# A change to a kernel

A Trainium2 kernel in raw Bass. Each change is traced through the code before it is run; then its result is given, and at the end why.

## The inputs

From the reference program:

~~~python
D_MODEL = 1024
BATCH = 1
SEQ = 512
DEPTH = 1
CHUNK = 64
CONV_CH = 512
CONV_WIDTH = 31
HG_HEADS = 4
HG_DK = 128
HG_DV = 128
HG_WIDTH = HG_HEADS * HG_DK
SB_HEADS = 8
SB_DH = 64
SB_WIDTH = SB_HEADS * SB_DH
N_BRANCH = 3
D_FF = 4 * D_MODEL
QBLK = 128
EPS = 1e-6
IN_SIZES = (CONV_CH, CONV_CH, HG_WIDTH, HG_WIDTH, HG_HEADS * HG_DV, HG_HEADS * HG_DV,
            SB_WIDTH, SB_WIDTH, SB_WIDTH, N_BRANCH * D_MODEL)
D_IN = int(sum(IN_SIZES))
SPLIT_IDX = [int(v) for v in np.cumsum(IN_SIZES)[:-1]]
_first_inputs = first_inputs
_narrow_inputs = first_inputs
DEPTH_2 = 2
N_HEADS = 8
HEAD_DIM = 128
D_ATTN = N_HEADS * HEAD_DIM
Q_BLOCK = 128
FORGET_BIAS = 2.0
D_RNN = D_MODEL
N_RNN_BLOCKS = 16
RNN_BLOCK = D_RNN // N_RNN_BLOCKS
CONV_WIDTH_2 = 4
LRU_C = 8.0
D_FF_2 = 2816
NORM_EPS = 1e-6
N_IN = 3 * D_ATTN + N_HEADS + 2 * D_RNN + 2 * D_MODEL
_drawn_inputs = setup_inputs
def setup_inputs(seed=0):
    out = dict(first_inputs(seed))
    for name, value in second_inputs(seed + 1).items():
        if name != "x":
            out[name + "_2"] = value
    return out
def setup_inputs(seed=0):
    import zlib
    import numpy as np
    out = dict(_drawn_inputs(seed))
    spreads = {}
    factors = {'gate_b': 4.997,
     'conv_ln_b': 3.172,
     'sb_qn_g': 4.384,
     'sb_kn_g': 3.059,
     'ffn1_norm_2': 4.953,
     'mix_norm_2': 4.656,
     'q_norm_2': 8.0,
     'k_norm_2': 8.0,
     'conv_b_2': 2.959,
     'lru_b_a_2': 8.0,
     'lru_b_x_2': 8.0,
     'ffn2_norm_2': 5.709}
    for name, (base, spread) in spreads.items():
        noise = np.random.default_rng([zlib.crc32(name.encode()), seed]).standard_normal(out[name].shape)
        drawn = base * np.exp(spread * noise) if base else spread * noise
        out[name] = __import__('jax').numpy.asarray(drawn.astype(out[name].dtype))
    for name, factor in factors.items():
        out[name] = (out[name] * factor).astype(out[name].dtype)
    return out
~~~

## The kernel

This version passes the check below. Parts that the changes do not touch are left out, as marked.

~~~python
from contextlib import ExitStack, contextmanager
import concourse.bass as bass
from concourse import mybir
F32 = mybir.dt.float32
F32R = mybir.dt.float32r
I8 = mybir.dt.int8
ALU = mybir.AluOpType
ACT = mybir.ActivationFunctionType
AX_X = mybir.AxisListType.X
P = 128
S = 512
D = 1024
KT = D // P
TT = S // P
RING = 3
WIDE = 4
MODS = 6 * KT
MOD_RING = 8
MOD_FIRST = 2 * KT
MOD_STEP = 4
CONV_CH = 512
CT = CONV_CH // P
TAPS = 31
PAD = TAPS - 1
HG_HEADS = 4
SB_HEADS = 8
SB_DH = 64
MLP_CHUNKS = 4 * D // (2 * P)
LAYERS = 2
HEADS = 8
LOW = 32
F_ROWS = LOW + HEADS
TAPS_2 = 4
FFN_CHUNKS = 2816 // (2 * P)
LRU_C = 8.0
EPS = 1e-6
NEG = -1e30
# ... lines 38 to 44 stand in the diff
for _name, _n in (("mod_b", MODS), ("norm1_g", KT), ("gate_b", 3 * KT), ("conv_w", TAPS * CT), ("conv_b", CT),
                  ("ln_g", CT), ("ln_b", CT), ("lb", HG_HEADS), ("hg_g", 1), ("sbq_g", 1), ("sbk_g", 1), ("norm2_g", KT)):
    PAR1[_name] = (sum(n for _, n in PAR1.values()), _n)
N_PAR1 = sum(n for _, n in PAR1.values())
PAR2 = {}
for _name, _n in (("ffn1_g", KT), ("mix_g", KT), ("ffn2_g", KT), ("b_q", KT), ("b_k", KT), ("b_v", KT), ("b_f", 1), ("b_xr", KT),
                  ("b_gr", KT), ("b_ga", KT), ("b_gn", KT), ("q_g", 1), ("k_g", 1), ("conv_w", TAPS_2 * KT), ("conv_b", KT),
                  ("b_a", KT), ("b_x", KT), ("lam", KT)):
    PAR2[_name] = (sum(n for _, n in PAR2.values()), _n)
N_PAR2 = sum(n for _, n in PAR2.values())
class Count:
    def __init__(self):
        self.n = 0
        self.turns = []
        self.ring = 2
        self.shift = 0
    def at(self, more=0):
        value = self.n + more
        for register, per in self.turns:
            value = register * per + value
        return value
    def widen(self):
        self.ring, self.shift = WIDE, (2 - self.n) % WIDE
    def quarter(self, more):
        value = 16 * ((self.n + more) // RING + 1)
        for register, per in self.turns:
            value = register * (16 * per // RING) + value
        return value
class Counts:
    def __init__(self):
        self.a = Count()
        self.act = Count()
        self.arg = Count()
        self.aux = Count()
        self.conv = Count()
        self.cum = Count()
        self.decay = Count()
        self.dve = Count()
        self.exp = Count()
        self.f = Count()
# ... lines 85 to 122 left out
def loop(eng, trips, counts, **per):
    before = {k: v.n for k, v in counts.named.items()}
    with eng.Fori(0, trips) as i:
# ... lines 126 to 137 left out
def build(nc, x_t, c_row, par1, par2, lru, mod_w, first, stream, out_t):
    with ExitStack() as ctx:
# ... lines 140 to 144 left out
        raw = sb("raw", [P, RING, D])
        w_hi = sb("w_hi", [P, RING, D], F32R)
        w_lo = sb("w_lo", [P, RING, D], F32R)
# ... lines 148 to 156 left out
        before = sb("before", [P, P])
# ... lines 158 to 198 left out
        U0, C0 = 0, CT * (PAD + S)
        D0 = C0 + CT * S
        Q0 = D0 + 16 * S
        assert Q0 + 3 * S <= N0
        conv_in, conv_out = area(U0, CT, PAD + S), xres[:, CT:2 * CT, :]
        hg_q, hg_k, hg_v, hg_g = (area(D0 + i * 4 * S, 4, S) for i in range(4))
        mod_stage, c_line = area(U0, MOD_RING, D), area(U0 + MOD_RING * D, D)[0:1, :]
        c_act = ps[:, 5:7, :].rearrange("p b s -> p (b s)")
        first_sq = area(U0 + (MOD_RING + 1) * D, KT, S)
        assert U0 + (MOD_RING + 1) * D + KT * S <= N0
        first_w = area(ARENA - BRANCH, FIRST, D)
# ... lines 210 to 230 left out
        late_stage, c_late = [area(D0 + 13 * S, D), area(N0 + S, D)], area(Q0, D)
        def spare_square(n):
            if n == 3 * HG_HEADS + CT - 1:
                return sq_sum
            return xres[:, (0 if n < CT + 2 else 6) + n % 2, :]
# ... lines 236 to 270 left out
        raw_loaded = [sem(f"raw_loaded{i}") for i in range(RING)]
        mod_used, mod_ready, c_ready, consts_ready = sem("mod_used"), sem("mod_ready"), sem("c_ready"), sem("consts_ready")
        hi_ready, lo_ready = sem("hi_ready"), sem("lo_ready")
        tiles_done, act_evacuated, dve_evacuated, aux_evacuated = (
            sem("tiles_done"), sem("act_evacuated"), sem("dve_evacuated"), sem("aux_evacuated"))
        tile_scaled = sem("tile_scaled")
        sq_ready, x_sq_ready, x_sq_added = sem("sq_ready"), sem("x_sq_ready"), sem("x_sq_added")
        square_full, square_split = sem("square_full"), sem("square_split")
        stat_done, rt_ready, normalised = sem("stat_done"), sem("rt_ready"), sem("normalised")
        t_ready, op_rounded, op_ready, hidden_ready = sem("t_ready"), sem("op_rounded"), sem("op_ready"), sem("hidden_ready")
        conv_ready, mean_done, centred = sem("conv_ready"), sem("mean_done"), sem("centred")
        gelu_ready, lru_scanned = sem("gelu_ready"), sem("lru_scanned")
        keep_asked, keep_ready, log_asked, log_ready = sem("keep_asked"), sem("keep_ready"), sem("log_asked"), sem("log_ready")
        decay_asked, decay_ready, level_ready, level_done, level_merged, head_done = (
            sem("decay_asked"), sem("decay_ready"), sem("level_ready"), sem("level_done"), sem("level_merged"), sem("head_done"))
        z_done, log1p_ready, sp_ready, arg_done, diag_ready, a_ready, sigmoid_ready = (
            sem("z_done"), sem("log1p_ready"), sem("sp_ready"), sem("arg_done"), sem("diag_ready"), sem("a_ready"),
            sem("sigmoid_ready"))
        spl_logged, spl_ready = (
            sem("spl_logged"), sem("spl_ready"))
        f_asked, f_logged, cum_ready = (
            sem("f_asked"), sem("f_logged"), sem("cum_ready"))
        gates_done, lru_ready, root_asked, root_ready = sem("gates_done"), sem("lru_ready"), sem("root_asked"), sem("root_ready")
        halves_turned = sem("halves_turned")
        scores_done, max_ready, exp_ready, probs_ready, turned, turned_copied = (
            sem("scores_done"), sem("max_ready"), sem("exp_ready"), sem("probs_ready"), sem("turned"), sem("turned_copied"))
        block = ctx.enter_context(nc.Block())
        @block.sync
        def _(sp):
            def load_x(i):
                sp.dma_start(xres[:, 2 * i:2 * i + 2, :], x_t[:, 2 * i:2 * i + 2, :]).then_inc(x_part_loaded[i], 16)
            sp.dma_start(c_line, c_row).then_inc(c_loaded, 16)
            load_x(0)
            load_x(1)
            sp.dma_start(params[:, 0:N_PAR1], par1).then_inc(par_loaded, 16)
            load_x(2)
            load_x(3)
            def load_mod(n):
                if n >= MOD_RING:
                    sp.wait_ge(mod_used, n + 1 - MOD_RING)
                sp.dma_start(mod_stage[:, n % MOD_RING, :], mod_w[n // 2 if n % 2 else KT + n // 2]).then_inc(mod_loaded[n % MOD_RING], 16)
            def load_raw(s):
# ... lines 313 to 325 stand in the diff
                    sp.dma_start(raw[:, s, :], stream[bass.ds(i * RING + s, 1)].rearrange("o p n -> p (o n)")
                                 ).then_inc(raw_loaded[s], 16)
            for m in range(KT):
                sp.wait_ge(dve_evacuated, V_TILES - KT + m + 1)
                sp.dma_start(out_t[:, m, :], xres[:, m, :]).then_inc(out_stored, 16)
            for s in range(RING):
                sp.wait_ge(raw_loaded[s], 16 * (UNITS // RING + 1))
            sp.wait_ge(out_stored, 16 * KT)
        @block.gpsimd
        def _(pool):
            pool.memset(ones[:, :], 1.0)
            pool.memset(cols[:, :], 0.0)
            pool.drain()
            pool.memset(eps_col, EPS)
            pool.memset(one_col, 1.0)
            pool.drain()
            pool.memset(cols[:, 127:128], 0.0).then_inc(consts_ready, 1)
            pool.memset(neg_tri_made, -1.0)
            pool.memset(before[:, :], 1.0)
            for t in (ident, hide_ge, hide_gt, pair_ones):
                pool.memset(t[:, :], 0.0)
            pool.memset(masks[:, :, :], 0)
            pool.memset(reset64, 1.0)
            pool.drain()
            pool.memset(reset64.rearrange("p (c t) -> p c t", t=64)[:, :, 0:1], 0.0)
            pool.drain()
            pool.memset(pair_ones[0:64, 0:64], 1.0)
            pool.drain()
            pool.memset(pair_ones[64:128, 64:128], 1.0)
            pool.drain()
            pool.affine_select(out=ident[:, :], in_=ident[:, :], compare_op=ALU.not_equal, fill=1.0, base=0,
                               pattern=[[-1, P]], channel_multiplier=1)
            pool.affine_select(out=neg_tri_made, in_=neg_tri_made, compare_op=ALU.is_ge, fill=0.0, base=0,
                               pattern=[[-1, P]], channel_multiplier=1)
            pool.affine_select(out=hide_gt[:, :], in_=hide_gt[:, :], compare_op=ALU.is_ge, fill=NEG, base=0,
                               pattern=[[-1, P]], channel_multiplier=1)
            pool.affine_select(out=before[:, :], in_=before[:, :], compare_op=ALU.is_gt, fill=0.0, base=0,
                               pattern=[[1, P]], channel_multiplier=-1)
            pool.affine_select(out=hide_ge[:, :], in_=hide_ge[:, :], compare_op=ALU.is_gt, fill=NEG, base=0,
                               pattern=[[1, P]], channel_multiplier=-1)
            pool.affine_select(out=masks[:, 7, :], in_=masks[:, 7, :], compare_op=ALU.not_equal, fill=1.0, base=0,
                               pattern=[[-1, P]], channel_multiplier=1)
            pool.drain()
            pool.wait_ge(first_rt, 1)
            for k in range(KT):
                pool.tensor_tensor(xres[:, k, :], xres[:, k, :], rt, ALU.mult).then_inc(x_scaled, 1)
            pool.memset(hg_s, 0.0)
            pool.memset(cum_split[:, :].bitcast(F32), 0.0)
            halves = [(m, masks[:, n, :].rearrange("p (b h i) -> p b h i", h=2, i=m)[:, :, 1, :]) for n, m in enumerate(LEVELS[2:])]
            for m, second in halves:
                pool.memset(second, 1)
            pool.drain()
            for m, second in halves:
                pool.affine_select(out=second, in_=second, compare_op=ALU.is_ge, fill=0.0, base=0,
                                   pattern=[[-2 * m, P // (2 * m)], [0, m]], channel_multiplier=1)
            pool.drain()
            for m, second in halves:
                pool.affine_select(out=second, in_=second, compare_op=ALU.is_ge, fill=0.0, base=m - 1,
# ... lines 384 to 396 stand in the diff
            def mm3(out, hi, lo, x_hi, x_lo, start, stop):
                pe.matmul(out, lo, x_hi, start=start, stop=False)
                pe.matmul(out, hi, x_lo, start=False, stop=False)
                return pe.matmul(out, hi, x_hi, start=False, stop=stop)
            def unit():
                pe.wait_ge(lo_ready, c.units.at(1))
                c.units.n += 1
                return (c.units.n - 1) % RING
            def bank_a():
                need(pe, act_evacuated, c.act.at(-1))
                c.act.n += 1
                return (c.act.n - 1) % 2
            def bank_v():
                need(pe, dve_evacuated, c.dve.at(1 - c.dve.ring))
                c.dve.n += 1
                return 2 + (c.dve.n - 1 + c.dve.shift) % c.dve.ring
            def tile(last):
                last.then_inc(tiles_done, 1)
                c.tiles.n += 1
            OF_A, OF_B = (a_hi, a_lo), (b_hi, b_lo)
            def project(bank, between=None, of=OF_A):
                s = unit()
                x_hi, x_lo = of
                for k in range(KT):
                    if between and k == KT // 2:
                        between()
                    w = slice(k * P, k * P + P)
                    last = mm3(ps[:, bank, :], w_hi[:, s, w], w_lo[:, s, w], x_hi[:, k, :], x_lo[:, k, :], k == 0, k == KT - 1)
                tile(last)
            def project_fresh(*banks, of=OF_A):
                slots = [unit() for _ in banks]
                x_hi, x_lo = of
                for k in range(KT):
                    pe.wait_ge(op_ready, c.op.at(k + 1))
                    w = slice(k * P, k * P + P)
                    last = [mm3(ps[:, bank, :], w_hi[:, s, w], w_lo[:, s, w], x_hi[:, k, :], x_lo[:, k, :], k == 0, k == KT - 1)
                            for s, bank in zip(slots, banks)]
                c.op.n += KT
                for made in last:
                    tile(made)
            def project_merged():
                x_hi, x_lo = OF_A
                slots, banks, last = [], [], [None, None]
                for first in (0, 4):
                    for i in range(2):
                        if first == 0:
                            slots.append(unit())
                            banks.append(bank_v())
                        for k in range(first, first + 4):
                            pe.wait_ge(op_ready, c.op.at(k + 1))
                            w = slice(k * P, k * P + P)
                            last[i] = mm3(ps[:, banks[i], :], w_hi[:, slots[i], w], w_lo[:, slots[i], w], x_hi[:, k, :], x_lo[:, k, :],
# ... lines 449 to 452 left out
            def project_half(first, after=None, fresh=False):
                s = unit()
                for m in range(2):
                    bank = bank_v()
                    for k in range(4):
                        if fresh and m == 0:
                            pe.wait_ge(op_ready, c.op.at(k + 1))
                        w = slice(k * 2 * P + m * P, k * 2 * P + m * P + P)
                        last = mm3(ps[:, bank, :], w_hi[:, s, w], w_lo[:, s, w], b_hi[:, first + k, :], b_lo[:, first + k, :],
# ... lines 462 to 465 left out
            def down(part):
                pe.wait_ge(hidden_ready, c.hid.at(2))
                c.hid.n += 2
                for _ in range(2):
                    s = unit()
                    for m in range(4):
                        bank = bank_v()
                        for k in range(2):
                            w = slice(k * 4 * P + m * P, k * 4 * P + m * P + P)
                            last = mm3(ps[:, bank, :], w_hi[:, s, w], w_lo[:, s, w], a_hi[:, 2 * part + k, :], a_lo[:, 2 * part + k, :],
# ... lines 476 to 510 left out
            def values_4(first):
                need(pe, aux_evacuated, c.aux.at(0))
                for u in range(4):
                    s = unit()
                    for t in range(TT):
                        for k in range(2):
                            w, f, tok = slice(k * S, k * S + S), 2 * u + k, slice(t * P, t * P + P)
                            start, stop = u == 0 and k == 0, u == 3 and k == 1
                            pe.matmul(ps[:, 4 + t, :], a_hi[:, f, tok], w_lo[:, s, w], start=start, stop=False)
                            pe.matmul(ps[:, 4 + t, :], a_lo[:, f, tok], w_hi[:, s, w], start=False, stop=False)
                            last = pe.matmul(ps[:, 4 + t, :], a_hi[:, f, tok], w_hi[:, s, w], start=False, stop=stop)
                    tile(last)
                c.aux.n += 1
            def values_2(between):
                pe.wait_ge(lo_ready, c.units.at(1))
                bank = None
                for t in range(TT):
                    if t % 2 == 0:
                        bank = bank_a()
                    tok, out = slice(t * P, t * P + P), ps[:, bank, (t % 2) * 2 * P:(t % 2 + 1) * 2 * P]
                    for f in range(KT):
                        if t == 0 and f == 4:
                            pe.wait_ge(lo_ready, c.units.at(2))
                        s = (c.units.n + f // 4) % RING
                        w = slice((f % 4) * 2 * P, (f % 4 + 1) * 2 * P)
                        pe.matmul(out, a_hi[:, f, tok], w_lo[:, s, w], start=f == 0, stop=False)
                        pe.matmul(out, a_lo[:, f, tok], w_hi[:, s, w], start=False, stop=False)
                        last = pe.matmul(out, a_hi[:, f, tok], w_hi[:, s, w], start=False, stop=f == KT - 1)
                    if t % 2:
                        tile(last)
                    between(t)
                c.units.n += 2
            pe.wait_ge(consts_ready, 1)
            pe.wait_ge(c_loaded, 16)
            for i in range(2):
                last = pe.matmul(ps[:, 5 + i, :], ones[0:1, 0:P], c_line[:, i * S:i * S + S], start=True, stop=True)
            last.then_inc(c_spread, 1)
            for i in range(4):
                pe.wait_ge(pair_squares, i + 1)
                last = pe.matmul(ps[:, 7, :], ones_p, first_sq[:, 2 * i, :], start=i == 0, stop=i == 3)
            last.then_inc(first_summed, 1)
            for _ in range(3):
                pe.matmul(ps[:, 4, :], ones_p, ones[:, :], start=True, stop=True)
            def project_first(*banks):
                pe.wait_ge(first_loaded, 16 * FIRST)
                for k in range(KT):
                    pe.wait_ge(first_ready, k + 1)
                    last = [pe.matmul(ps[:, bank, :], first_w[:, i, k * P:k * P + P], xres[:, k, :], start=k == 0, stop=k == KT - 1)
                            for i, bank in enumerate(banks)]
                for made in last:
                    tile(made)
            def conv_mean():
                pe.wait_ge(aux_evacuated, c.aux.at(0))
                pe.wait_ge(conv_ready, c.conv.at(1))
                c.conv.n += 1
                for j in range(CT):
# ... lines 567 to 575 stand in the diff
            for h in range(2 * HG_HEADS):
                project(bank_a())
            pe.wait_ge(dve_evacuated, c.dve.at(0))
            values_4(0)
            for h in range(HG_HEADS):
                project(bank_a(), conv_mean if h == HG_HEADS - 1 else None)
            def gates():
                project(bank_a())
                project(bank_a())
            def hgrn_level(h, n):
                m = ((0,) + LEVELS)[n]
                bank = 4 + c.level.n % 2
                if m:
                    pe.wait_ge(level_ready, c.ready.at(1))
                    c.ready.n += 1
                else:
                    pe.wait_ge(log_asked, h + 1)
                need(pe, level_merged, c.level.at(-1))
                ke, qe = (hg_x[:, (n - 1) % 2, :], hg_x[:, (n - 1) % 2, :]) if m else (hg_k[:, h, :], hg_q[:, h, :])
                if m == 256:
                    for j in range(2):
                        last = pe.matmul(ps[:, bank, j * 256:j * 256 + 256], ke[:, j * P:j * P + P], qe[:, 256:512], start=True, stop=True)
                elif m == 128:
                    for j in range(2):
                        last = pe.matmul(ps[:, bank, j * P:j * P + P], ke[:, 2 * j * P:2 * j * P + P],
                                         qe[:, (2 * j + 1) * P:(2 * j + 2) * P], start=True, stop=True)
                else:
                    for j in range(TT):
                        t = slice(j * P, j * P + P)
                        last = pe.matmul(ps[:, bank, t], ke[:, t], qe[:, t], start=True, stop=True)
                last.then_inc(level_done, 1)
                c.level.n += 1
            def hgrn_out(h):
                pe.wait_ge(level_merged, c.level.at(0))
                pe.wait_ge(op_ready, c.op.at(0))
                d = slice(h * P, h * P + P)
                for j in range(TT):
# ... lines 613 to 619 left out
            def beside_values(t):
                hgrn_level(0, t)
                if t == 1:
                    stats(CT)
# ... lines 624 to 635 left out
            c.op.n += CT
            project(bank_a(), lambda: hgrn_level(0, 4))
            hgrn_level(0, 5)
            project(bank_a(), lambda: stats_level(0, 6, pair_ones[:, :]))
            hgrn_level(0, 7)
            project(bank_a(), lambda: stats_level(0, 8, pair_ones[:, :]))
            hgrn_level(0, 9)
            project(bank_a())
            for h in range(1, HG_HEADS):
                pe.wait_ge(op_ready, c.op.at(0))
                project_half(0, lambda m: beside_conv(h, m))
                project(bank_a(), lambda: norm_level(h))
                hgrn_level(h, 3)
                project(bank_a(), lambda: stats_level(h, 4, pair_ones[:, :]))
                hgrn_level(h, 5)
                project(bank_a(), lambda: stats_level(h, 6, pair_ones[:, :]))
                hgrn_level(h, 7)
                project(bank_a(), lambda: hgrn_level(h, 8))
# ... lines 654 to 657 left out
            def sb_pair(g, last_outs):
                steps = [(i, j) for j in (3, 2, 1, 0) for i in range(2)]
                def z_pair(j):
                    need(pe, a_ready, c.z.at(-2))
                    for i in range(2):
                        part = slice(i * SB_DH, i * SB_DH + SB_DH)
                        pe.matmul(ps[:, 4 + c.z.n % 4, 0:SB_W[j]], sb_k[part, g, j * P:j * P + P], sb_q[part, g, j * P:S],
                                  start=True, stop=False, skip_group_check=True).then_inc(z_done, 1)
                        c.z.n += 1
                def arg(i, j):
                    pe.wait_ge(sp_ready, c.arg.at(1))
                    bank, w = 4 + c.arg.n % 4, SB_W[j]
                    for e in range(TT - 1, j, -1):
                        for part in sb_split[i][e]:
                            pe.matmul(ps[:, bank, (e - j) * P:w], neg_tri[:, 0:1].to_broadcast([P, P]), part,
                                      start=False, stop=False, skip_group_check=True)
                    for n, part in enumerate(sb_split[i][j]):
                        last = pe.matmul(ps[:, bank, 0:w], neg_tri[:, :], part, start=False, stop=n == 1, skip_group_check=True)
                    last.then_inc(arg_done, 1)
                    c.arg.n += 1
                def outs(bank):
                    pe.wait_ge(a_ready, c.a.at(2 * TT))
                    c.a.n += 2 * TT
                    for j in range(TT):
                        for i in range(2):
                            part, d = slice(i * SB_DH, i * SB_DH + SB_DH), (2 * g + i) * SB_DH
                            last = pe.matmul(ps[part, bank, j * P:S], sb_v[:, j, d:d + SB_DH], sb_a[i][j], start=j == 0, stop=j == TT - 1)
# ... lines 685 to 690 left out
                for m in range(4):
                    if m == 0 and last_outs:
                        out_bank = bank_a()
# ... lines 694 to 697 left out
                    project(bank_a(), beside_gate)
# ... lines 699 to 708 left out
                if g == 3:
                    tile(outs(bank_a()))
# ... lines 711 to 720 left out
            for m in range(2, KT):
                project(bank_v())
            x_stats()
            def mlp_up():
                project(bank_a(), of=OF_B)
                project(bank_a(), of=OF_B)
            c.dve.ring = WIDE
            project_fresh(bank_a(), bank_a(), of=OF_B)
# ... lines 729 to 733 left out
            def ffn():
                def up():
                    for bank in (bank_a, bank_a, bank_v, bank_v):
                        project(bank(), of=OF_B)
                c.dve.ring = WIDE
                project_fresh(bank_a(), bank_a(), of=OF_B)
                project(bank_v(), split_stats, OF_B)
                project(bank_v(), of=OF_B)
# ... lines 742 to 748 left out
            def lru_gates(pair):
# ... lines 750 to 759 left out
                low, high, i_gate = slice(0, HALF), slice(HALF, P), i_gates[pair % 2]
# ... lines 761 to 770 left out
            def attend(g, n):
                if n < 8:
# ... lines 773 to 778 left out
                    w = slice(0, (r + 1) * P)
# ... lines 780 to 793 left out
                if n in (6, 10):
# ... lines 795 to 797 left out
                    bank = bank_v()
# ... lines 799 to 802 left out
            def queries_keys_values(g, beside):
                for n in range(4):
                    project(bank_a(), lambda: beside(2 * n))
# ... lines 806 to 814 left out
            for layer in range(LAYERS):
                ffn()
                project_fresh(bank_a(), bank_a(), of=OF_B)
                def units_of(bank, of=OF_A, between=None):
                    project(bank(), between, of)
                    project(bank(), of=of)
                units_of(bank_v, OF_B, split_stats)
                units_of(bank_a, OF_B)
                project(bank_v(), of=OF_B)
                lru_gates(0)
                project_fresh(bank_a(), bank_a())
                project(bank_a())
                lru_gates(1)
                project(bank_a())
                units_of(bank_a)
                units_of(bank_a)
                lru_gates(2)
                units_of(bank_a)
# ... lines 833 to 835 left out
                for m in range(0, KT, 2):
# ... lines 837 to 841 left out
                    project(bank_v(), of=OF_B)
                    project(bank_v(), of=OF_B)
                for g in range(1, 4):
                    queries_keys_values(g, lambda n: attend(g - 1, n))
                for m in range(KT):
                    project(bank_a(), lambda: attend(3, 2 * m) if 2 * m < STEPS else None)
# ... lines 848 to 852 left out
                for m in range(KT):
                    project(bank_v(), of=OF_B)
# ... lines 855 to 858 left out
                for m in range(2, KT):
                    project(bank_v())
                ffn()
        @block.scalar
        def _(act):
# ... lines 864 to 869 left out
            def round_unit(slot, loaded):
                act.wait_ge(raw_loaded[slot], loaded)
                act.activation(w_hi[:, slot, :], raw[:, slot, :], ACT.Copy).then_inc(hi_ready, 1)
            def tick(ahead=0):
                need(act, tiles_done, c.tiles.at(ahead))
                round_unit((c.units.n + LEAD) % RING, c.units.quarter(LEAD))
# ... lines 876 to 922 left out
                    else:
                        act.activation(dst[:, k, :], t, ACT.Identity, bias=shift[:, k:k + 1]).then_inc(op_rounded, 1)
                    c.t.n += 1
            def x_square(k):
                if k >= 2:
                    act.wait_ge(x_sq_added, c.sums.at(max(k - 2, 1)))
                act.activation(tt[:, k % 2, :], xres[:, k, :], ACT.Square).then_inc(x_sq_ready, 1)
                if k == KT - 1:
                    c.sums.n += KT - 2
            act.preload_act_table_set("silu_and_others")
            def first_square(k):
                act.wait_ge(x_part_loaded[k // 2], 16)
                act.activation(first_sq[:, k, :], xres[:, k, :], ACT.Square).then_inc(even_squares, 1)
            first_square(0)
            act.wait_ge(c_spread, 1)
            act.activation(c_act, c_act, ACT.Silu).then_inc(c_ready, 1)
            for k in range(2, KT, 2):
                first_square(k)
            logs()
            act.wait_ge(keep_asked, 1)
            act.activation(keep, keep, ACT.Exp).then_inc(keep_ready, 1)
            act.wait_ge(consts_ready, 1)
            act.wait_ge(first_summed, 1)
            act.activation(rt, ps[:, 7, :], ACT.Ln, bias=eps_col, scale=1.0 / D)
            act.drain()
            act.activation(rt, rt, ACT.Exp, scale=-0.5).then_inc(first_rt, 1)
            act.wait_ge(mod_ready, 1)
            for k in range(KT):
                act.wait_ge(mod_used, 2 * k + 2)
                act.activation(scale1[:, k:k + 1], modp[:, KT + k:KT + k + 1], ACT.Identity, scale=par(PAR1, "norm1_g", k), bias=first_bias[:, k:k + 1])
                act.activation(first_shift[:, k:k + 1], modp[:, k:k + 1], ACT.Identity, bias=par(PAR1, "mod_b", k))
                act.drain()
                act.wait_ge(x_scaled, k + 1)
                act.activation(xres[:, k, :], xres[:, k, :], ACT.Identity, scale=scale1[:, k:k + 1], bias=first_shift[:, k:k + 1]
                               ).then_inc(first_ready, 1)
                act.drain()
                act.activation(a_hi[:, k, :], xres[:, k, :], ACT.Copy).then_inc(op_rounded, 1)
# ... lines 960 to 966 stand in the diff
                    tick()
                need(act, dve_evacuated, c.dve.at(-2))
                evacuate(sgate[:, j % 2, :], ACT.Sigmoid)
            for h in range(HG_HEADS):
                tick()
                evacuate(hg_q[:, h, :], ACT.Silu)
            for h in range(HG_HEADS):
                tick()
                evacuate(hg_k[:, h, :], ACT.Sigmoid, scale=-1.0)
            def values_4(dst):
                for u in range(4):
                    tick()
                    c.tiles.n += 1
                act.wait_ge(tiles_done, c.tiles.at(0))
                for t in range(TT):
                    last = act.activation(dst[:, t, :], ps[:, 4 + t, :], ACT.Copy)
                last.then_inc(aux_evacuated, 1)
            values_4(hg_v)
            for h in range(HG_HEADS - 1):
                tick()
                evacuate(hg_g[:, h, :], ACT.Silu)
            def gates(table, name, first):
                for m in range(2):
                    tick()
                    need(act, dve_evacuated, c.dve.at(0))
                    evacuate(sgate[:, m, :], ACT.Sigmoid, bias=par(table, name, first + m))
            def hgrn_log():
                logs()
                act.wait_ge(log_asked, c.log.at(1))
                c.log.n += 1
                act.activation(hg_log, hg_log, ACT.Ln).then_inc(log_ready, 1)
            def hgrn_decays(*ns):
                for n in ns:
                    act.wait_ge(decay_asked, c.decay.at(1))
                    c.decay.n += 1
                    act.activation(hg_e[:, n % 2, :], hg_e[:, n % 2, :], ACT.Exp).then_inc(decay_ready, 1)
            def sb_value(group, b):
# ... lines 1004 to 1030 left out
            for j in range(2, CT):
# ... lines 1032 to 1041 left out
            for j in range(CT):
# ... lines 1043 to 1049 left out
            for j in range(CT):
# ... lines 1051 to 1098 left out
            act.wait_ge(op_ready, KT + CT + HG_HEADS)
            act.dma_start(c_late, c_row.to_broadcast([P, D])).then_inc(c_loaded, 16)
# ... lines 1101 to 1188 left out
            def norm(dst, shift):
# ... lines 1190 to 1194 left out
                inverse_rms(D)
                round_tiles(dst, range(KT), shift)
            def raw_rms():
# ... lines 1198 to 1201 left out
                inverse_rms(D, sign=-1.0)
# ... lines 1203 to 1311 left out
            def attend(g, n):
                if n < 8:
                    b, w = c.exp.n % 2, slice(0, (n % 4 + 1) * P)
# ... lines 1315 to 1485 left out
        def _(dve):
# ... lines 1487 to 1495 left out
            def low_part(dst, src_hi, tile):
                dve.wait_ge(op_rounded, c.rounded.at(1))
                c.rounded.n += 1
                return dve.tensor_tensor(dst, tile, src_hi.bitcast(F32), ALU.subtract)
# ... lines 1500 to 1505 left out
            def split_square():
# ... lines 1507 to 1509 left out
                dve.tensor_tensor(sq_lo, sq_sum, sq_hi.bitcast(F32), ALU.subtract).then_inc(square_split, 1)
# ... lines 1511 to 1520 left out
            def raw_low(g, m):
                dve.wait_ge(op_rounded, c.rounded.at(1))
                c.rounded.n += 1
                dve.scalar_tensor_tensor(b_lo[:, m, :], xres[:, m, :], par(PAR2, g, m), b_hi[:, m, :].bitcast(F32), ALU.mult, ALU.subtract
# ... lines 1525 to 1535 left out
            def norm(hi, lo, scale, shift=None, beside=None):
# ... lines 1537 to 1541 left out
                for k in range(KT):
# ... lines 1543 to 1551 left out
                    else:
                        dve.wait_ge(op_rounded, c.rounded.at(1))
                        c.rounded.n += 1
                        dve.scalar_tensor_tensor(lo[:, k, :], t, shift[:, k:k + 1], hi[:, k, :].bitcast(F32), ALU.add, ALU.subtract
# ... lines 1556 to 1567 left out
            dve.tensor_tensor(keep, lb, lb, ALU.subtract).then_inc(keep_asked, 1)
            dve.scalar_tensor_tensor(first_bias, par(PAR1, "mod_b", KT, KT), 1.0, par(PAR1, "norm1_g", 0, KT), ALU.add, ALU.mult
                                     ).then_inc(mod_ready, 1)
            def keep_columns():
# ... lines 1572 to 1576 left out
                dve.tensor_tensor(keep, keep, keep, ALU.subtract)
# ... lines 1578 to 1602 left out
            def conv_pair(first):
# ... lines 1604 to 1607 left out
                with dve.Fori(1, TAPS - 1) as tap:
                    dve.drain()
                    for j, acc in both:
                        dve.scalar_tensor_tensor(acc, conv_in[:, j, bass.ds(tap, S)], params[:, bass.ds(tap * CT + (taps + j), 1)], acc,
                                                 ALU.mult, ALU.add)
                dve.drain()
                for j, acc in both:
                    at = taps + (TAPS - 1) * CT + j
# ... lines 1616 to 1635 left out
            class Head:
# ... lines 1637 to 1643 left out
                def scans(self):
                    dve.wait_ge(log_ready, self.h + 1)
                    dve.tensor_tensor_scan(hg_b64, reset64, hg_log, 0.0, ALU.mult, ALU.add)
                    for e in range(2):
                        part = slice(e * 256, e * 256 + 256)
                        dve.tensor_tensor_scan(hg_b256[:, part], ones[:, part], hg_log[:, part], 0.0, ALU.mult, ALU.add)
                    dve.drain()
                def exponents(self, n):
# ... lines 1652 to 1657 left out
                    else:
                        dve.tensor_tensor(e[:, :, 1, :], b[:, :, 1, :], middle, ALU.subtract)
                    dve.tensor_tensor(e[:, :, 0, :], middle, b[:, :, 0, :], ALU.subtract).then_inc(decay_asked, 1)
# ... lines 1661 to 1735 left out
            def conv_low():
                for j in range(CT):
# ... lines 1738 to 1744 left out
            for j in range(CT):
# ... lines 1746 to 1755 left out
            for j in range(CT):
# ... lines 1757 to 1783 left out
            def sb_pair(g):
                steps = [(i, j) for j in (3, 2, 1, 0) for i in range(2)]
                need(dve, arg_done, c.arg.at(0))
                for n in range(10):
# ... lines 1788 to 1800 left out
                    if n < 8:
# ... lines 1802 to 1810 left out
                        dve.tensor_tensor(lo, t, hi.bitcast(F32), ALU.subtract).then_inc(sp_ready, 1)
# ... lines 1812 to 1859 left out
            c.sq.n += 3 * HG_HEADS + CT + 2
# ... lines 1861 to 1864 left out
            def hidden(part, m, t):
                n = 2 * part + m
# ... lines 1867 to 1869 left out
                dve.tensor_tensor(a_lo[:, n, :], t, a_hi[:, n, :].bitcast(F32), ALU.subtract).then_inc(hidden_ready, 1)
# ... lines 1871 to 2025 left out
            def forget_sums():
                dve.wait_ge(f_logged, c.cum.at(1))
                dve.scalar_tensor_tensor(f_row, f_row, 0.0, f_abs, ALU.min, ALU.subtract)
# ... lines 2029 to 2036 left out
                dve.tensor_tensor(low, row_tile[LOW:F_ROWS, :], low.bitcast(F32), ALU.subtract).then_inc(cum_ready, 1)
# ... lines 2038 to 2106 left out
def kernel(**inputs):
    import numpy as np
    import concourse.bacc as bacc
    from concourse.bass_utils import run_bass_kernel_spmd as run
    a = {k: np.asarray(v) for k, v in inputs.items()}
    def tall(v):
        return np.ascontiguousarray(np.reshape(v, (-1, P)).T)
    def units(w):
        return w.reshape(KT, P, -1, P).transpose(2, 1, 0, 3).reshape(-1, P, D)
    def halves(w):
        return w.reshape(4, P, 4, 2 * P).transpose(2, 1, 0, 3).reshape(4, P, D)
    def moving(w):
        rows = D // w.shape[1]
        return w.reshape(KT // rows, rows, P, -1).transpose(0, 2, 1, 3).reshape(-1, P, D)
    def downs(w):
        return w.reshape(-1, 2, P, 2, 4 * P).transpose(0, 3, 2, 1, 4).reshape(-1, 2, P, D)
# ... lines 2123 to 2133 left out
    gate = units(cut(4608, 3 * D))
    order = weave((units(cut(0, 512)), 1), (units(cut(512, 512)), 1))
    order += list(units(cut(1024, 1024))) + list(moving(cut(2048, 512))) + list(units(cut(2560, 512)))
    sb_qk = weave((units(cut(3072, 512)), 1), (units(cut(3584, 512)), 1))
    conv_proj, hgrn_proj = halves(a["w_conv_proj"][0]), halves(a["w_hgrn_proj"][0])
    order += list(moving(cut(4096, 256))) + sb_qk[0:2] + list(gate[0:2])
    for h in range(1, HG_HEADS):
        order += [conv_proj[h - 1]] + sb_qk[2 * h:2 * h + 2] + list(gate[2 * h:2 * h + 2])
    order += [conv_proj[3]] + list(moving(cut(4352, 256)))
    for g in range(4):
        order += list(gate[8 + 2 * g:10 + 2 * g]) + list(gate[16 + 2 * g:18 + 2 * g]) + [hgrn_proj[g]]
    order += list(halves(a["w_sb_proj"][0]))
    order += list(units(a["w_out"][0]))
    order += chunks([w1[2 * i:2 * i + 2] for i in range(MLP_CHUNKS)], w2)
    lru, par2 = [], []
    for l in range(LAYERS):
        def ffn(n):
            g, u = units(a[f"ffn{n}_w_gate_2"][l]), units(a[f"ffn{n}_w_up_2"][l])
            return chunks([list(g[2 * i:2 * i + 2]) + list(u[2 * i:2 * i + 2]) for i in range(FFN_CHUNKS)], downs(a[f"ffn{n}_w_down_2"][l]))
        w, b = a["w_in_2"][l], a["b_in_2"][l]
        at = 3 * D + HEADS
        order += ffn(1)
        recurrent = weave((units(cut(at, D)), 2), (units(cut(at + D, D)), 2))
        forget = np.zeros((D, P), np.float32)
        forget[:, 0:HEADS] = forget[:, LOW:LOW + HEADS] = w[:, 3 * D:at]
        order += recurrent[0:6] + list(units(forget)) + recurrent[6:16]
        qkv = [list(units(cut(2 * P * g, 2 * P))) + list(units(cut(D + 2 * P * g, 2 * P))) + list(moving(cut(2 * D + 2 * P * g, 2 * P)))
               for g in range(4)]
        gated = weave((units(cut(at + 3 * D, D)), 2), (units(a["w_o_rnn_2"][l]), 2))
        order += gated[0:2] + qkv[0] + gated[2:] + qkv[1] + qkv[2] + qkv[3]
        order += list(units(cut(at + 2 * D, D))) + list(units(a["w_o_attn_2"][l]))
        order += list(units(a["w_out_2"][l]))
        order += ffn(2)
        block = np.zeros((P, 2, KT, P // 2), np.float32)
        for n, name in enumerate(("lru_w_a_2", "lru_w_x_2")):
            pairs = a[name][l].reshape(KT, 2, 64, 64)
            block[0:64, n] = pairs[:, 1 - n].transpose(1, 0, 2)
            block[64:128, n] = pairs[:, n].transpose(1, 0, 2)
        lru.append(block.reshape(P, -1))
        b_f = np.zeros((P, 1), np.float32)
        b_f[0:HEADS, 0] = b_f[LOW:LOW + HEADS, 0] = b[3 * D:at]
        par2.append(np.concatenate([
            tall(a["ffn1_norm_2"][l]), tall(a["mix_norm_2"][l]), tall(a["ffn2_norm_2"][l]), tall(b[0:D]), tall(b[D:2 * D]),
            tall(b[2 * D:3 * D]), b_f, tall(b[at:at + D]), tall(b[at + D:at + 2 * D]), tall(b[at + 2 * D:at + 3 * D]),
            tall(b[at + 3 * D:at + 4 * D]), tall(a["q_norm_2"][l]), tall(a["k_norm_2"][l]), tall(a["conv_w_2"][l]),
            tall(a["conv_b_2"][l]), tall(a["lru_b_a_2"][l]), tall(a["lru_b_x_2"][l]), tall(a["lru_lambda_2"][l])], axis=1))
    early, order = order[:FIRST], order[FIRST:]
    assert len(order) == UNITS
    order += [np.zeros((P, D), np.float32)] * RING
    twice = lambda v: np.concatenate([v, v], axis=1)
    par1 = np.concatenate([
        tall(a["mod_b"]), tall(a["norm1_g"]), tall(a["gate_b"]), tall(a["conv_w"]), tall(a["conv_b"]), tall(a["conv_ln_g"]),
        tall(a["conv_ln_b"]), tall(a["hgrn_lb"]), tall(a["hgrn_norm_g"]), tall(twice(a["sb_qn_g"])), tall(twice(a["sb_kn_g"])),
        tall(a["norm2_g"])], axis=1)
    arrays = {
        "x_t": np.ascontiguousarray(a["x"][0].T.reshape(KT, P, S).transpose(1, 0, 2)),
        "c_row": np.ascontiguousarray(a["c"]),
        "par1": np.ascontiguousarray(par1),
        "par2": np.ascontiguousarray(np.stack(par2)),
        "lru": np.ascontiguousarray(np.stack(lru)),
        "mod_w": np.ascontiguousarray(a["mod_w"][0].T.reshape(MODS, P, D)),
        "first": np.ascontiguousarray(np.stack(early)),
        "stream": np.ascontiguousarray(np.stack(order)),
    }
    nc = bacc.Bacc("TRN2", target_bir_lowering=False, num_devices=1, dynamic_dma_scratch_size=1024)
    args = [nc.dram_tensor(f"in_{n}", v.shape, F32, kind="ExternalInput").ap() for n, v in arrays.items()]
    out = nc.dram_tensor("out_t", (P, KT, S), F32, kind="ExternalOutput").ap()
    build(nc, *args, out)
    r = run(nc, [{f"in_{n}": v for n, v in arrays.items()}], core_ids=[0])
    return np.ascontiguousarray(r.results[0]["out_t"].transpose(2, 1, 0).reshape(1, S, D))
~~~

## The check

Each version is built for the chip and then run in the instruction-level simulator with its race detector on. The run must end, and the outputs must be finite and agree with the reference within bounds. A version can fail by a data race, a semaphore race, a deadlock, NaN or inf, wrong values, a read of memory that it has not written, or a refusal by the build. The simulator fills memory that was never written with NaN and refuses most reads of bytes that still belong to an earlier tile.

## Change 1, to the kernel above

~~~diff
--- before.py
+++ after.py
@@ -38,7 +38,7 @@
 LEVELS = (256, 128, 64, 32, 16, 8, 4, 2, 1)
 STEPS = 8 + 3
 V_TILES = (4 + 4 * 2 * 3 + 8 + 8 * MLP_CHUNKS) + LAYERS * (2 * 10 * FFN_CHUNKS + 3 + 8 + 8 + 8 + 8)
-FIRST = 3
+FIRST = 4
 UNITS = (60 - FIRST + 12 + 8 + 64) + LAYERS * (2 * 66 + 1 + 16 + 24 + 16 + 16 + 8)
 LEAD = 2
 PAR1 = {}
@@ -313,13 +313,11 @@
                 sp.dma_start(raw[:, s, :], stream[s]).then_inc(raw_loaded[s], 16)
             for n in range(MOD_FIRST):
                 load_mod(n)
-                if n == 3:
+                if n == 1:
                     for i in range(FIRST):
                         sp.dma_start(first_w[:, i, :], first[i]).then_inc(first_loaded, 16)
-                if n == 13:
-                    load_raw(0)
-            load_raw(1)
-            load_raw(2)
+            for s in range(RING):
+                load_raw(s)
             with sp.Fori(1, UNITS // RING + 1) as i:
                 for s in range(RING):
                     sp.wait_ge(lo_ready, i * RING + (s + 1 - RING))
@@ -384,13 +382,18 @@
                                    pattern=[[2 * m, P // (2 * m)], [0, m]], channel_multiplier=-1)
             pool.drain()
             pool.memset(cols[:, 127:128], 0.0).then_inc(masks_ready, 1)
+            def low_unit(s):
+                for q in range(4):
+                    part = slice(q * 2 * P, (q + 1) * 2 * P)
+                    last = pool.tensor_tensor(w_lo[:, s, part], raw[:, s, part], w_hi[:, s, part].bitcast(F32), ALU.subtract)
+                last.then_inc(lo_ready, 1)
             with pool.Fori(0, UNITS // RING) as i:
                 for s in range(RING):
                     pool.wait_ge(hi_ready, i * RING + (s + 1))
-                    for q in range(4):
-                        part = slice(q * 2 * P, (q + 1) * 2 * P)
-                        last = pool.tensor_tensor(w_lo[:, s, part], raw[:, s, part], w_hi[:, s, part].bitcast(F32), ALU.subtract)
-                    last.then_inc(lo_ready, 1)
+                    low_unit(s)
+            for s in range(UNITS % RING):
+                pool.wait_ge(hi_ready, UNITS - UNITS % RING + s + 1)
+                low_unit(s)
         @block.tensor
         def _(pe):
             c = Counts()
@@ -567,9 +570,10 @@
                     last = pe.matmul(ps[:, 6, :], ones_p, conv_out[:, j, :], start=j == 0, stop=j == CT - 1)
                 last.then_inc(mean_done, 1)
             c.dve.ring = WIDE
-            project_first(bank_v(), bank_a(), bank_v())
-            project_fresh(bank_a())
-            for j in range(2, CT):
+            project_first(bank_v(), bank_a(), bank_v(), bank_a())
+            project_fresh(bank_v())
+            project(bank_a())
+            for j in range(3, CT):
                 project(bank_v())
                 project(bank_a())
             c.dve.ring = 2
@@ -960,7 +964,7 @@
                 if k >= KT - LEAD:
                     round_unit(k + LEAD - KT, 16)
             for j in range(CT):
-                if j > 1:
+                if j > 2:
                     tick()
                 pass_v()
                 if j:
~~~

### Trace

1. The diff, in order.
 - `FIRST` 3 to 4: alters `UNITS`, the size of `first_w`, and the split of `order` into `early` and the streamed units.
 - sync queue: the `first` DMAs move from after mod 3 to after mod 1; raw slots 0, 1, 2 are all loaded after the 16 mod loads. The Fori after them is unchanged text.
 - gpsimd: the body becomes `low_unit(s)`, with a tail for `UNITS % RING` units (`hi_ready`, `lo_ready`, `w_lo`).
 - tensor: `project_first` takes four banks, `project_fresh` one V bank, then one A tile, then j=3 only.
 - scalar: the first tick in the j loop is guarded by `j > 2` instead of `j > 1`.

2. The constants. Before: 60-3+12+8+64 = 141; per layer 132+1+16+24+16+16+8 = 213, twice 426; `UNITS` = 567 = 189*3. After: 140+426 = 566 = 188*3 + 2. `assert len(order) == UNITS` holds, because one more unit moves into `early`. With `RING` zero units, `stream` has 569 entries.

3. PSUM banks of the first tiles. Ring is 4 and shift 0. `bank_v` gives 2, `bank_a` 0, `bank_v` 3, `bank_a` 1, all distinct. `project_fresh(bank_v())` gives bank 4, used before only by the PE warm-up matmuls. `project(bank_a())` gives bank 0 again with `need(pe, act_evacuated, 1)`. j=3 gives bank 5, then bank 1. Could bank 5 still hold `c_act`, which the mod work reads? `project_first` waits `first_ready` up to 8, and scalar raises the eighth only after `mod_used` reaches 16, so the first 16 mods have finished with it. That closes bank 5.

4. Order of tiles. Before, the kinds were v a v, a, then v a v a. Now they are v a v a, v, a, then v a. The sequence is the same, and `weave` still supplies value and gate alternately, so the consumers see the same tile numbers. `tile(made)` runs over the four last matmuls in issue order. The Trainium skill's TensorE page says matmuls complete in program order, so the counts are honest.

5. Does scalar overwrite `w_hi` too early? Tick t rounds unit t+2 into the slot of unit t-1, which is tile t+3 now. Its wait must therefore be at least t+4.
 - j=1: tick 0 after three tiles; slot 2 is fresh.
 - j=2: tick 1 comes after `pass_v`, with 5 tiles; it needs 5 (tile 4, unit 0).
 - j=3: tick 2 with 6 tiles, needs 6; tick 3 with 7, needs 7.
 - First hg_q tick: t=4 with 8, needs 8.
 The ticks number 4 for four streamed units. Had the guard stayed `j > 1`, there would be five; the edit matches.

6. Can the start deadlock? Units 0 and 1 are rounded at k=6 and 7 with `raw_loaded` at 16. Sync issues those loads after mod 15, whose wait is `mod_used` >= 8. Mod consumption has no printed dependence on raw data. Tick 0 rounds unit 2 once tiles 0 to 2 are done, before tile 6 needs it. The delay of raw 0 costs time only.

7. The larger `first_w`. `area(ARENA - BRANCH, FIRST, D)` grows from 3072 to 4096 words per partition. `ARENA`, `BRANCH` and the areas placed there are in left-out lines, so overlap with another early writer cannot be decided here. The wait `16 * FIRST` is now 64 and four DMAs raise it by 16 each, so the full sum means all landed. The DMAs issued after mod 1 have no wait ahead of them on the queue, and neither had the ones after mod 3, since `load_mod` waits only from n=8.
 `xres` is read by four tiles instead of three. `conv_out` aliases its upper half, but how the convolution waits is left out. The last `project_first` matmul is the one that signals tile 3, whose sigmoid the second channel group of the pair requires.

8. gpsimd. The Fori covers i = 0..187, waits 1 to 564, units 0 to 563. The tail waits `UNITS - 2 + s + 1` = 565 and 566 with slots 0 and 1, and 564 % 3 = 0, 565 % 3 = 1. PE's last wait is `lo_ready` >= 566, which the tail supplies. The operands are those of the old body, all in SBUF. The tail is correct.

9. sync. Prologue: units 0, 1, 2. `sp.Fori(1, UNITS // RING + 1)` was `Fori(1, 190)`, 189 trips, and loaded 3..569, 570 in all. Now it is `Fori(1, 189)`, 188 trips, loading 3..566, 567 in all. The first trip has i=1, s=0: wait 1, load unit 3. A middle trip i=100, s=1: wait 299, load unit 301. The last i=188, s=2: wait 564, load unit 566. Each slot is loaded 189 times, ending at 16*189 = 3024. The final waits ask 16*(188+1) = 3024, satisfied. Unlike gpsimd, sync received no tail.

10. Is 567 enough for scalar? `round_unit((c.units.n + LEAD) % RING, c.units.quarter(LEAD))` rounds two units ahead. Two units are rounded before any tick, then one per consumed unit.
 - Before: 567 ticks, rounded units 0..568; the highest is below the 570 loaded. The zero padding serves exactly these.
 - After: 566 ticks, rounded units 0..567. The last tick is number 565: slot 567 % 3 = 0, threshold 16*(567//3 + 1) = 16*190 = 3040.
 Slot 0 ends at 3024. Unit 567 exists in `stream` as padding, but nobody loads it.

11. Could the last tick be absent? Scalar's final `ffn` is left out. Against a special case, PE calls `ffn()` with no argument in both places in each layer, and non-final calls need a tick per unit to keep the lead. In the printed stretches every consumed unit has a tick: four in step 5, one per hg tile, four in `values_4`. The passing version's padding and its extra sync trip also fit a rounding that runs past the last unit. A hidden guard on the last tick cannot be excluded. The preceding tick, 564, rounds unit 566 into slot 2 with threshold 16*189 = 3024, which is met.

12. Consequence. Scalar waits on `raw_loaded[0]` >= 3040, while sync has left its load loop. No other queue raises that semaphore, so scalar never ends the block on any schedule. Any tile it should still pass afterwards stalls too.

13. Weighing. The early reshuffle, banks, tick order and gpsimd tail all hold. The enlarged `first_w` is open only through unseen layout, though nothing printed contradicts it. The truncated division in the sync loop leaves the stream one unit short of scalar's lead, a certain hang if each unit has its tick. The forecast is a deadlock at the very end, in scalar's last rounding.

Verdict before the run: it deadlocks (chance of passing: 12 in 100).

### Result

The version deadlocked.

~~~text
DeadlockException: Deadlock detected!
simulate(): machine quiescent with 6 timeline(s) still parked — deadlock:
  The program has branches, so an instruction said to be still to come may never run.
  Core 0: ACT is stuck at I-15203 (Activation, kernel.py:876): raw_loaded0 (Sem128) is 3024 and must be >= 3040. Everything found on this core that adds to it has run; SP I-103 (DMACopy, kernel.py:324) is the last in program order.
  Core 0: PE is stuck at I-19210 (EventSemaphore, just after kernel.py:403): barrier_Pool_Activation_PE_DVE_SP_release (Sem97) is 0 and must be >= 1. PL I-19217 (EventSemaphore) would add 4, but comes 1 instruction after I-19216, where PL is stuck.
  Core 0: SP is stuck at I-19214 (EventSemaphore): barrier_Pool_Activation_PE_DVE_SP_release (Sem97) is 0 and must be >= 1. PL I-19217 (EventSemaphore) would add 4, but comes 1 instruction after I-19216, where PL is stuck.
  Core 0: PL is stuck at I-19216 (EventSemaphore, just after kernel.py:388): barrier_Pool_Activation_PE_DVE_SP_gather (Sem96) is 3 and must be >= 4. ACT I-19207 (Drain, just after kernel.py:876) would add 1, but comes 2 instructions after I-15203, where ACT is stuck.
  Core 0: DVE is stuck at I-19212 (EventSemaphore, just after kernel.py:1843): barrier_Pool_Activation_PE_DVE_SP_release (Sem97) is 0 and must be >= 1. PL I-19217 (EventSemaphore) would add 4, but comes 1 instruction after I-19216, where PL is stuck.
~~~

## Trying a fix

Step 10 found it: ACT waits for `raw_loaded0` 3040, unit 567, while SP's cut `UNITS // RING` loop leaves 3024. A repair owes SP a tail after that loop, since one more full trip would wait for `lo_ready` 567 against 566, plus matching final waits.

~~~diff
--- before.py
+++ after.py
@@ -324,9 +324,12 @@
                     sp.dma_start(raw[:, s, :], stream[bass.ds(i * RING + s, 1)].rearrange("o p n -> p (o n)")
                                  ).then_inc(raw_loaded[s], 16)
+            for s in range(UNITS % RING):
+                sp.wait_ge(lo_ready, UNITS - UNITS % RING + s + 1)
+                sp.dma_start(raw[:, s, :], stream[UNITS - UNITS % RING + RING + s]).then_inc(raw_loaded[s], 16)
             for m in range(KT):
                 sp.wait_ge(dve_evacuated, V_TILES - KT + m + 1)
                 sp.dma_start(out_t[:, m, :], xres[:, m, :]).then_inc(out_stored, 16)
             for s in range(RING):
-                sp.wait_ge(raw_loaded[s], 16 * (UNITS // RING + 1))
+                sp.wait_ge(raw_loaded[s], 16 * (UNITS // RING + 1 + (s < UNITS % RING)))
             sp.wait_ge(out_stored, 16 * KT)
         @block.gpsimd
~~~

The tail waits for `lo_ready` 565 and 566, which gpsimd reaches, and loads units 567 and 568, the last of 569 stream entries. Slots 0 and 1 end at 3040, slot 2 at 3024, matching the final waits. Unit 568 is loaded but never rounded, as unit 569 was before. The enlarged `first_w` remains the main risk: an overlap in the unseen layout could still show as a race or wrong values, though the run got to its end. Chance of passing: 88 in 100.

The patched version passed the check.

The run confirms the cause: both tail loads come in, ACT's last wait is met and the outputs agree; the patched version was not run on a chip. It cures the fault and keeps the change whole. Unit 568 is loaded but not rounded, a spare transfer. The enlarged `first_w`, the forecast's main risk, brought no failure in this run. The tail and the changed final waits were run together, so neither is proven alone. The try's closing words need a correction: the run of change 1 did not get to its end, but stopped at scalar's last rounding.

## Why change 1 failed

The rule is that a ring's loader must supply every unit that its furthest-ahead reader rounds. Here that is `UNITS + LEAD` units, not `UNITS`. It comes from `c.units.quarter(LEAD)`, whose waits do not shrink when the loader's trip count is truncated.

Before the change `UNITS` was 567 = 189·3, so the division was exact, and the three first loads covered the lead with one unit to spare.

The code's arithmetic, with the message's 3024 against 3040, decides the case. The Trainium skill's page on hangs lists unsatisfiable semaphore waits as a cause, so a chip would hang too (not run).

The trace in hindsight. The forecast of a deadlock was right. Steps 9 and 10 decided it, and the message confirmed both.

In step 10, "The zero padding serves exactly these" holds of the 570 loads but not of the rounded units. The old padding was three units, 567 to 569, of which scalar rounded only 567 and 568; 569 was loaded and not rounded.

Step 11 rested on the left-out final `ffn` and inferred the last tick; the message proves that it exists. Step 7 left the enlarged `first_w` open because `ARENA` and `BRANCH` are not printed; the patched version keeps `FIRST = 4` and met no fault there in the simulator; the layout itself is still not printed.

To carry over. When a change alters a count that a ring loop divides by its slots, recount each engine's loop for the remainder, including the engine that runs ahead by a lead. A tail added on a queue that issues no loads, here gpsimd, does not supply the loads another queue's look-ahead needs.
